# A change to a kernel

A Trainium2 kernel in raw Bass. Each change is traced through the code before it is run; then its result is given, and at the end why.

## The inputs

From the reference program:

~~~python
D_MODEL = 1024
BATCH = 1
SEQ = 256
DEPTH = 2
DEC_BATCH = 1
DEC_SEQ = 1024
PAST_LEN = 256
GRID_W = 64
N_HEADS = 8
QK_NOPE = 64
QK_ROPE = 32
QK_DIM = QK_NOPE + QK_ROPE
V_HEAD = 64
Q_LORA = 384
KV_LORA = 256
CONV_CH = 512
CONV_K = 3
FNET_GROUPS = 4
N_EXPERTS = 16
EXPERT_FF = 512
CAPACITY_FACTOR = 2
ROPE_THETA = 10000.0
EPS = 1e-6
Q_BLOCK = 128
IN0_COLS = Q_LORA + KV_LORA + QK_ROPE + 3 * CONV_CH
MIX0_OUT = N_HEADS * V_HEAD + CONV_CH
kernel_name = 'hybrid_mla_shortconv_fnet_ec_diffusion_step'
_drawn_inputs = setup_inputs
def setup_inputs(seed: int = 0) -> dict:
    key = jax.random.key(seed)
    ks = iter(jax.random.split(key, 40))
    f32 = jnp.float32
    def nrm(shape, scale):
        return jax.random.normal(next(ks), shape, f32) * scale
    def gain(n):
        return 1.0 + 0.05 * jax.random.normal(next(ks), (n,), f32)
    inp = {}
    inp['x_prompt'] = nrm((BATCH, SEQ, D_MODEL), 1.0)
    inp['x_sample'] = nrm((DEC_BATCH, DEC_SEQ, D_MODEL), 1.0)
    inp['c'] = nrm((DEC_BATCH, D_MODEL), 1.0)
    inp['cache_c_kv_l0'] = nrm((DEC_BATCH, PAST_LEN, KV_LORA), 1.0)
    inp['cache_k_rope_l0'] = nrm((DEC_BATCH, PAST_LEN, QK_ROPE), 1.0)
    inp['c_ctx'] = nrm((D_MODEL,), 1.0)
    inp['norm1_l0'] = gain(D_MODEL)
    inp['norm2_l0'] = gain(D_MODEL)
    inp['w_mod_l0'] = nrm((D_MODEL, 6 * D_MODEL), D_MODEL ** -0.5)
    inp['b_mod_l0'] = nrm((6 * D_MODEL,), 0.02)
    inp['w_in_l0'] = nrm((D_MODEL, IN0_COLS), D_MODEL ** -0.5)
    inp['q_a_norm_l0'] = gain(Q_LORA)
    inp['w_q_up_l0'] = nrm((Q_LORA, N_HEADS * QK_DIM), Q_LORA ** -0.5)
    inp['q_norm_l0'] = gain(QK_DIM)
    inp['kv_a_norm_l0'] = gain(KV_LORA)
    inp['w_kv_up_l0'] = nrm((KV_LORA, N_HEADS * (QK_NOPE + V_HEAD)), KV_LORA ** -0.5)
    inp['k_norm_l0'] = gain(QK_DIM)
    inp['conv_w_l0'] = nrm((CONV_K, CONV_CH), CONV_K ** -0.5)
    inp['w_o_l0'] = nrm((MIX0_OUT, D_MODEL), MIX0_OUT ** -0.5)
    inp['w_router_l0'] = nrm((D_MODEL, N_EXPERTS), D_MODEL ** -0.5)
    inp['w_gate_l0'] = nrm((N_EXPERTS, D_MODEL, EXPERT_FF), D_MODEL ** -0.5)
    inp['w_up_l0'] = nrm((N_EXPERTS, D_MODEL, EXPERT_FF), D_MODEL ** -0.5)
    inp['w_down_l0'] = nrm((N_EXPERTS, EXPERT_FF, D_MODEL), EXPERT_FF ** -0.5)
    inp['norm1_l1'] = gain(D_MODEL)
    inp['norm2_l1'] = gain(D_MODEL)
    inp['w_mod_l1'] = nrm((D_MODEL, 6 * D_MODEL), D_MODEL ** -0.5)
    inp['b_mod_l1'] = nrm((6 * D_MODEL,), 0.02)
    inp['w_f_l1'] = nrm((D_MODEL, D_MODEL), D_MODEL ** -0.5)
    inp['w_router_l1'] = nrm((D_MODEL, N_EXPERTS), D_MODEL ** -0.5)
    inp['w_gate_l1'] = nrm((N_EXPERTS, D_MODEL, EXPERT_FF), D_MODEL ** -0.5)
    inp['w_up_l1'] = nrm((N_EXPERTS, D_MODEL, EXPERT_FF), D_MODEL ** -0.5)
    inp['w_down_l1'] = nrm((N_EXPERTS, EXPERT_FF, D_MODEL), EXPERT_FF ** -0.5)
    return inp
def setup_inputs(seed=0):
    import zlib
    import numpy as np
    out = dict(_drawn_inputs(seed))
    spreads = {}
    factors = {'cache_c_kv_l0': 3.856,
     'cache_k_rope_l0': 6.15,
     'q_a_norm_l0': 5.23,
     'q_norm_l0': 8.0,
     'k_norm_l0': 7.612,
     'b_mod_l1': 2.693,
     'norm1_l1': 2.677,
     'norm2_l1': 3.282}
    for name, (base, spread) in spreads.items():
        noise = np.random.default_rng([zlib.crc32(name.encode()), seed]).standard_normal(out[name].shape)
        drawn = base * np.exp(spread * noise) if base else spread * noise
        out[name] = __import__('jax').numpy.asarray(drawn.astype(out[name].dtype))
    for name, factor in factors.items():
        out[name] = (out[name] * factor).astype(out[name].dtype)
    return out
~~~

## The kernel

This version passes the check below. Parts that the changes do not touch are left out, as marked.

~~~python
from contextlib import ExitStack, contextmanager
import numpy as np
import concourse.bass as bass
from concourse import mybir
F32 = mybir.dt.float32
F32R = mybir.dt.float32r
U32 = mybir.dt.uint32
ALU = mybir.AluOpType
ACT = mybir.ActivationFunctionType
AX = mybir.AxisListType
P = 128
D = 1024
KD = D // P
# ... lines 14 to 18 left out
HEADS, NOPE, ROPE, VH = 8, 64, 32, 64
# ... lines 20 to 25 left out
NE, FF = 16, 512
# ... lines 27 to 36 left out
BANK = 512
class Chain:
    def __init__(self, eng, sem):
        self.eng, self.sem, self.base, self.n = eng, sem, 0, 0
    def add(self, instruction):
        instruction.then_inc(self.sem, 1)
        self.n += 1
    def settle(self):
        self.eng.wait_ge(self.sem, self.base + self.n)
    def link(self, instruction):
        self.add(instruction)
        self.settle()
    @contextmanager
    def over(self, count, per):
        start = self.base + self.n
        with self.eng.Fori(0, count) as i:
            self.base, self.n = start + i * per, 0
            yield i
            assert self.n == per, f"{self.n} links in the loop, {per} said"
        self.base, self.n = start + count * per, 0
class Lasting:
    def __init__(self, s):
        self.ident = s.sb("ident", [P, P])
        self.cond, self.gains = s.sb("cond", [P, KD, 2]), s.sb("gains", [P, 3, KD])
        self.scale1, self.shift1 = s.sb("scale1", [P, 2, KD]), s.sb("shift1", [P, 2, KD])
        self.scale2, self.shift2 = ([s.sb(f"{name}_l{layer}", [P, 2, KD]) for layer in range(2)] for name in ("scale2", "shift2"))
        self.at_s, self.at_p = s.sb("at_s", [P, NE], U32), s.sb("at_p", [CAP_P, NE], U32)
        self.g_s = s.sb("g_s", [P, NE])
        self.partner = s.sb("partner", [P, 1 + ST // 2], U32)
        self.at_p4, self.g_p4 = s.sb("at_p4", [P, NE // 4], U32), s.sb("g_p4", [P, NE // 4])
def wait(eng, sem, value):
    if not isinstance(value, int) or value > 0:
        eng.wait_ge(sem, value)
def turns(eng, count, body, ch=None, per=0):
# ... lines 71 to 74 left out
class Stage:
    ended = []
    def __init__(self, nc, name, outermost=False):
        self.nc, self.name, self.stack, self.own, self.outermost = nc, name, ExitStack(), [], outermost
# ... lines 79 to 91 left out
    def sb(self, name, shape, dt=F32, **where):
        return self.stack.enter_context(self.nc.sbuf_tensor(f"{self.name}_{name}", shape, dt, **where))
    def ps(self, name, banks=1):
        return self.stack.enter_context(self.nc.psum_tensor(f"{self.name}_{name}", [P, banks * BANK], F32))
    def sem(self, name):
        self.own.append(self.nc.alloc_semaphore(f"{self.name}_{name}"))
        return self.own[-1]
    def sems(self, name, n):
# ... lines 100 to 107 stand in the diff
        self.w_in, self.bias_in = s.sems("w_mod_in", buffers), s.sems("mod_bias_in", 2)
# ... lines 109 to 115 stand in the diff
    def wants_columns(group):
# ... lines 117 to 123 stand in the diff
        if i < len(self.groups):
            layer, g = self.groups[i]
            if i < 2:
                sp.wait_ge(self.zeroed, 1 + len(self.bias))
            else:
                sp.wait_ge(self.rows_ready, i - 1)
            for q in range(self.Q):
                lo = g * self.WIDE + q * BANK
                sp.dma_start(self.bias[i % 2][self.R * q:self.R * q + 2, :],
                             self.t[f"b_mod_l{layer}"][lo:lo + BANK].partition_broadcast(2)).then_inc(self.bias_in[i % 2], 16)
    def store(self, sp, i):
        layer, g = self.groups[i]
        sp.wait_ge(self.rows_ready, i + 1)
        for q in range(self.Q):
            lo = g * self.WIDE + q * BANK
            sp.dma_start(self.t[f"mod_rows_l{layer}"][:, lo:lo + BANK], self.rows[i % 2][self.R * q:self.R * q + 2, :]).then_inc(self.rows_out[i % 2], 16)
    def clear(self, dve):
# ... lines 141 to 148 stand in the diff
                pe.wait_ge(self.zeroed, 1 + len(self.bias))
            wait(pe, self.rows_ready, i)
            wait(pe, self.columns, self.turns_before(i))
        for q in range(self.Q):
            last = pe.matmul(self.bank[self.R * q:self.R * q + 2, :], self.per.cond[:, k, :], self.w[b][:, q * BANK:(q + 1) * BANK],
                             start=(k == 0), stop=(k == KD - 1), skip_group_check=True)
        last.then_inc(self.w_used, 1)
    def turn(self, pe, i):
        if self.wants_columns(self.groups[i]):
            pe.wait_ge(self.rows_ready, i + 1)
            for j in range(BANK // P):
# ... lines 160 to 166 stand in the diff
        dve.tensor_tensor(self.rows[i % 2][:], self.bank, self.bias[i % 2][:], ALU.add).then_inc(self.rows_ready, 1)
    def keep_columns(self, dve, i):
        if not self.wants_columns(self.groups[i]):
            return
        layer, g = self.groups[i]
        per = self.per
        blocks = self.bank.rearrange("p (j q r) -> p r q j", j=BANK // P, q=self.Q)
# ... lines 174 to 177 left out
        dve.wait_ge(self.turned, self.turns_before(i + 1))
        for c in range(2):
            if (layer, g) == (0, 0):
                dve.tensor_copy(pairs(per.shift1[:, c, :]), piece(c, 0))
                last = dve.scalar_tensor_tensor(out=pairs(per.scale1[:, c, :]), in0=piece(c, 2), scalar=1.0, in1=pairs(per.gains[:, 0, :]),
                                                op0=ALU.add, op1=ALU.mult)
            elif g == 1:
                last = dve.tensor_copy(pairs(per.shift2[layer][:, c, :]), piece(c, 2))
            else:
                last = dve.scalar_tensor_tensor(out=pairs(per.scale2[layer][:, c, :]), in0=piece(c, 0), scalar=1.0,
                                                in1=pairs(per.gains[:, 1 + layer, :]), op0=ALU.add, op1=ALU.mult)
        last.then_inc(self.columns, 1)
def projections(nc, t, per, room):
# ... lines 191 to 195 left out
    with Stage(nc, "proj") as s:
# ... lines 197 to 218 left out
        turn = s.sb("turn", [P, 4, HEADS, ROPE // 2])
# ... lines 220 to 231 left out
        mod = Modulation(s, t, per, [(0, 0)], up[:, 0:BANK], len(w_mod), w_mod, 1)
        mod_tp = up[:, BANK:2 * BANK]
        rows_in, turned, silu_done, spread = s.sem("rows_in"), s.sem("turned"), s.sem("silu_done"), s.sem("spread")
        w_lat_in, w_up_in, w_part_in = s.sem("w_lat_in"), s.sem("w_up_in"), s.sems("w_part_in", 3)
        gains_in, conv_in, rope_in, lat_in = s.sem("gains_in"), s.sem("conv_in"), s.sem("rope_in"), s.sem("lat_in")
        x_in = s.sems("x_in", 2)
        ms_ready, x_ready, h_ready = s.sem("ms_ready"), s.sem("x_ready"), s.sem("h_ready")
        tp_full, tp_free = s.sems("tp_full", 2), s.sems("tp_free", 2)
# ... lines 240 to 248 left out
        taps_full, taps_kept, mixed, conv_out = s.sem("taps_full"), s.sem("taps_kept"), s.sem("mixed"), s.sems("conv_out", 2)
# ... lines 250 to 283 left out
        with nc.Block() as block:
            @block.sync
            def _(sp):
                sp.dma_start(cond_rows[:], t["cond"]).then_inc(rows_in, 16)
# ... lines 288 to 356 left out
            def _(pool):
                for n in range(NT):
                    if n == 2:
                        mod.load_bias(pool, 0)
                    wait(pool, x_ready, n - 1)
                    pool.dma_start(x_t[n % 2][:], t["x"][n * P:(n + 1) * P, :]).then_inc(x_in[n % 2], 16)
            @block.tensor
            def _(pe):
# ... lines 365 to 492 left out
            def _(act):
                ch = Chain(act, a_chain)
                def x_square(n):
# ... lines 496 to 498 left out
                    act.activation(rstd[:], ms[:], ACT.Sqrt, bias=eps[:], scale=1.0 / D).then_inc(ms_ready, 1)
                def latent_squares(n):
# ... lines 501 to 503 left out
                    act.activation(lrstd[:, 0:1], lms[:, 0:1], ACT.Sqrt, bias=eps[:], scale=1.0 / QL).then_inc(lms_ready, 1)
                    act.activation(lrstd[:, 1:2], lms[:, 1:2], ACT.Sqrt, bias=eps[:], scale=1.0 / KVL).then_inc(lms_ready, 1)
# ... lines 506 to 522 left out
                def query_root(n):
                    act.wait_ge(q_sum, n + 1)
                    act.activation(q_ms[:, 1, :], q_ms[:, 0, :], ACT.Sqrt, bias=eps[:], scale=1.0 / QK).then_inc(q_ms_ready, 1)
                def key_root(n):
                    act.wait_ge(k_sum, kv_uses[n] + 1)
                    act.activation(k_ms[:, 1, :], k_ms[:, 0, :], ACT.Sqrt, bias=eps[:], scale=1.0 / QK).then_inc(k_ms_ready, 1)
# ... lines 529 to 572 left out
            def _(dve):
                ch = Chain(dve, v_chain)
                def normalise_x(n):
                    dve.wait_ge(ms_ready, n + 1)
                    ch.link(dve.reciprocal(rstd[:], rstd[:]))
                    dve.tensor_scalar(xh[:], x_t[n % 2][:], rstd[:], None, ALU.mult).then_inc(x_ready, 1)
                def modulate(n):
                    c, dst = (0 if n < PT else 1), h_t[n // 2 % 2][:, :, (n % 2) * P:(n % 2 + 1) * P]
                    for b in range(2):
                        dve.wait_ge(tp_full[b], tp_uses["x", n] + 1)
                        rows = slice(4 * b, 4 * b + 4)
                        dve.tensor_tensor(dst[:, rows, :], tp[b][:].rearrange("p (k c) -> p k c", k=4),
                                          per.scale1[:, c, rows].unsqueeze(2).broadcast_to([P, 4, P]), ALU.mult).then_inc(tp_free[b], 1)
# ... lines 586 to 588 left out
                def compress(n):
# ... lines 590 to 594 left out
                    dve.scalar_tensor_tensor(out=dst[:, 0:QL], in0=lp[:, 0:QL], scalar=lrstd[:, 0:1], in1=lat_gain[:, 0:QL],
                                             op0=ALU.mult, op1=ALU.mult).then_inc(lat_ready, 1)
                    dve.scalar_tensor_tensor(out=dst[:, QL:QL + KVL], in0=lp[:, BANK:BANK + KVL], scalar=lrstd[:, 1:2],
                                             in1=lat_gain[:, QL:QL + KVL], op0=ALU.mult, op1=ALU.mult).then_inc(lat_ready, 1)
# ... lines 599 to 610 left out
                def gate(n):
# ... lines 612 to 616 left out
                    dve.tensor_tensor(here[:, :, 1:PAIR + 1], cv[1 - n % 2][:].rearrange("p (j c) -> p j c", j=JH), u_sb[:], ALU.mult).then_inc(c_kept, 1)
# ... lines 618 to 639 left out
                def convolve(p, half):
                    dve.wait_ge(b_kept, 2 * p + half + 1)
                    dve.tensor_tensor(region(p, half), region(p, half), gate_b[:, p % 2, half * JH:(half + 1) * JH, :], ALU.mult).then_inc(mixed, 1)
                def sums(sq, ready_in, value, out, ready):
# ... lines 644 to 649 left out
                def normalise_heads(src, dst, ms_, n, gain, freed, ready):
# ... lines 651 to 664 left out
                    dve.tensor_tensor(pair[:, :, :, 0], turn[:, 0, :, :], turn[:, 1, :, :], ALU.subtract).then_inc(ready, 1)
                    dve.tensor_tensor(pair[:, :, :, 1], turn[:, 2, :, :], turn[:, 3, :, :], ALU.add).then_inc(ready, 1)
# ... lines 667 to 684 left out
                dve.wait_ge(mod.columns, 1)
# ... lines 686 to 727 left out
def attention(nc, t, per, room):
# ... lines 729 to 733 left out
    with Stage(nc, "attn") as s:
        q_p, keys_p, keys_s = room.q_p[0:QK], room.keys_p[0:QK], s.sb("keys_s", [QK, HEADS, K])
        vals_p, vals_s = s.sb("vals_p", [P, PT, HEADS * VH]), s.sb("vals_s", [P, ST + CT, HEADS * VH])
        q_s = [s.sb(f"q_s{u}", [QK, HEADS * P]) for u in range(2)]
        pr = [s.sb(f"pr{b}", [P, K]) for b in range(2)]
        pr_t = [s.sb(f"pr_t{b}", [P, K]) for b in range(4)]
        least = s.sb("least", [P, len(SPANS)])
        neg, total, inv = ([s.sb(f"{name}{b}", [P, 2]) for b in range(2)] for name in ("neg", "total", "inv"))
# ... lines 742 to 748 stand in the diff
        t_full, v_kept, a_kept = s.sem("t_full"), s.sem("v_kept"), s.sem("a_kept")
        o_full, o_kept, chain = s.sem("o_full"), s.sem("o_kept"), s.sem("chain")
        def context(n):
            return n < HEADS
        def through(n, for_context, for_latent):
            return for_context * min(n + 1, HEADS) + for_latent * max(n + 1 - HEADS, 0)
        def banks_through(n):
            return through(n, 1, len(SPANS))
        def group(p):
# ... lines 758 to 768 stand in the diff
            def _(sp):
                sp.dma_start(vals_p[:], t["v"][0:SEQ, :].rearrange("(m p) c -> p m c", p=P)).then_inc(vp_in, 16)
                def query(tile):
                    n = PT + tile
# ... lines 773 to 779 left out
                for i in range(2):
                    mod.load_bias(sp, i)
                for n in range(mod.NB):
                    mod.load(sp, n)
# ... lines 784 to 793 left out
                for n in range(SLOTS_N + 2):
                    if n == SLOTS_N - HEADS:
                        room.load_output_weights(sp, t)
                        sp.wait_ge(o_out[0], 48)
                        room.load_first(sp, t)
# ... lines 799 to 805 stand in the diff
                        store(group(n // 2 - 1))
                    tile, h = divmod(n + 2 - HEADS, HEADS)
                    if h == HEADS - 1 and 0 <= tile < ST - 2:
                        sp.wait_ge(s_full, banks_through(n + 2))
                        query(tile + 2)
                for u in range(2):
                    sp.wait_ge(mod.rows_out[u], 16 * mod.Q * ((len(mod.groups) + 1 - u) // 2))
                sp.wait_ge(o_out[0], 16 * (O_GROUPS // 2 + 1))
                sp.wait_ge(o_out[1], 16 * (O_GROUPS // 2 + 1))
            @block.tensor
            def _(pe):
                def scores(n):
# ... lines 818 to 829 left out
                    for k, (lo, hi) in enumerate(SPANS):
                        if context(n - 2):
                            pe.wait_ge(v_kept, through(n - 2, 1, 2))
                        elif k < 2:
# ... lines 834 to 837 left out
                def turn(n):
# ... lines 839 to 851 left out
                def mix(p):
# ... lines 853 to 865 left out
                    for m in range(count):
                        for side in range(2):
                            n = 2 * p + side
                            h = n % HEADS
                            last = pe.matmul(o_ps[VH * side:VH * (side + 1), base:base + width], vals[:, m, h * VH:(h + 1) * VH],
                                             pr_t[n % 4][:, m * width:(m + 1) * width], start=(m == 0), stop=(m == count - 1), skip_group_check=True)
# ... lines 872 to 874 left out
                for n in range(SLOTS_N + 2):
                    if n < SLOTS_N:
                        turn(n)
                    if n >= 2 and n % 2 == 0:
                        mix(n // 2 - 1)
# ... lines 880 to 889 stand in the diff
                    b = n % 2
                    act.wait_ge(neg_ready, n + 1)
                    wait(act, t_full, banks_through(n - 2))
                    if context(n):
                        for a in range(PT):
                            cols = slice(a * SEQ, (a + 1) * SEQ)
                            act.activation(pr[b][:, cols], sc[b][:, cols], ACT.Exp, bias=neg[b][:, a:a + 1], scale=-1.0,
                                           accum_out=total[b][:, a:a + 1]).then_inc(p_ready, 1)
                    else:
                        act.activation(pr[b][:], sc[b][:, 0:K], ACT.Exp, bias=neg[b][:, 0:1], scale=-1.0, accum_out=total[b][:, 0:1]).then_inc(p_ready, 1)
# ... lines 900 to 930 left out
            @block.vector
            def _(dve):
                ch = Chain(dve, chain)
                def guard(n):
# ... lines 935 to 942 left out
                    ch.settle()
# ... lines 944 to 958 left out
                mod.clear(dve)
# ... lines 960 to 962 left out
                for n in range(SLOTS_N):
                    keep(n)
                    if n + 1 < SLOTS_N:
                        invert(n + 1)
                    for task, m in mod_tasks(n - 1):
# ... lines 968 to 975 stand in the diff
    R, Q = 32, 4
    FIRST_P, ALL, JOINT = 64, 64 + NE, 14
    ROUNDS = CAP_S // 8
    TILES, CONDITION = (4, 4, 2), (1, 1, 0)
    ROWS = R + NE
    BANK_OF = (0, 1, 1)
    def __init__(self, s, t, per, layer, banks, tp, reverse):
        self.t, self.per, self.layer, self.banks, self.tp, self.reverse = t, per, layer, banks, tp, reverse
        self.w_r, self.w_rs, self.bias = s.sb("w_r", [P, KD, NE]), s.sb("w_rs", [P, 2, KD, NE]), s.sb("bias", [P, 2])
        self.lg_sb = [s.sb(f"lg_sb{b}", [P, BANK]) for b in range(2)]
        logits_s, logits_p = s.sb("logits_s", [P, ST, self.R]), s.sb("logits_p", [P, PT, self.R])
        self.pads = (logits_s, logits_p)
        self.halves = logits_s[:].rearrange("p (j h) r -> p j h r", h=2)
        self.logits = {1: logits_s[:, :, 0:NE], 0: logits_p[:, :, 0:NE]}
        self.top = {1: s.sb("top_s", [P, ST]), 0: s.sb("top_p", [P, PT])}
        self.den = {1: s.sb("den_s", [P, ST]), 0: s.sb("den_p", [P, PT])}
        rows = self.ROWS
        self.aff, self.left = s.sb("aff", [rows, DEC // 2]), s.sb("left", [self.ALL, DEC // 2])
        self.best, self.at = s.sb("best", [self.ALL, CAP_S + CAP_P]), s.sb("at", [self.ALL, CAP_S + CAP_P], U32)
        self.prompts, self.chosen = slice(self.FIRST_P, self.ALL), slice(8 * self.JOINT, 8 * self.JOINT + CAP_P)
        self.at_pf, self.lists = s.sb("at_pf", [self.ALL, CAP_P]), s.sb("lists", [rows, 3, CAP_S])
        self.merge, self.later, self.moved = s.sb("merge", [P, 4, rows]), s.sb("later", [P, NE]), s.sb("moved", [P, NE])
        self.w_r_in, self.prepared, self.bias_full, self.bias_kept = s.sem("w_r_in"), s.sem("prepared"), s.sem("bias_full"), s.sem("bias_kept")
        self.lg_full, self.lg_kept, self.turned, self.read = s.sems("lg_full", 2), s.sems("lg_kept", 2), s.sems("turned", 2), s.sems("read", 2)
        self.shifted, self.raised, self.aff_ready = s.sems("shifted", 2), s.sems("raised", 2), s.sems("aff_ready", 2)
        self.tables_ready, self.near_kept, self.lists_ready, self.columns_full = s.sem("tables_ready"), s.sem("near_kept"), s.sem("lists_ready"), s.sem("columns_full")
# ... lines 1002 to 1005 left out
    def load(self, sp):
        sp.dma_start(self.w_r[:], self.t[f"w_router_l{self.layer}"].rearrange("(k p) e -> p k e", p=P)).then_inc(self.w_r_in, 16)
    def make_bias(self, pe):
        pe.wait_ge(self.w_r_in, 16)
        pe.wait_ge(self.prepared, 3)
        for c in range(2):
            for k in range(KD):
                last = pe.matmul(self.banks[0][0:NE, c:c + 1], self.w_r[:, k, :], self.per.shift2[self.layer][:, c, k:k + 1], start=(k == 0), stop=(k == KD - 1))
# ... lines 1014 to 1030 left out
    def turn_affinities(self, pe, c):
# ... lines 1032 to 1037 left out
        else:
            pe.wait_ge(self.read[1], 2)
            for n in range(PT):
                last = pe.matmul(self.banks[1][self.prompts, n * P:(n + 1) * P], self.logits[0][:, n, :], self.per.ident[:], start=True, stop=True,
                                 skip_group_check=True)
            last.then_inc(self.turned[1], 1)
    def turn_lists(self, pe):
        per, rows = self.per, self.ROWS
# ... lines 1046 to 1056 left out
    def keep_bias(self, act):
        act.wait_ge(self.bias_full, 1)
        act.wait_ge(self.prepared, 3)
        act.activation(self.bias[0:NE, :], self.banks[0][0:NE, 0:2], ACT.Copy).then_inc(self.bias_kept, 1)
        act.wait_ge(self.bias_kept, 1)
    def keep_batch(self, act, b):
# ... lines 1063 to 1065 left out
        act.activation(self.lg_sb[u][:, 0:n], self.banks[u][:, 0:n], ACT.Identity, bias=self.bias[:, c:c + 1]).then_inc(self.lg_kept[u], 1)
# ... lines 1067 to 1076 left out
        for bank in self.banks:
            last = dve.memset(bank, 0.0)
        last.then_inc(self.prepared, 1)
    def prepare_tables(self, dve):
# ... lines 1081 to 1084 left out
        for c in range(2):
            dve.tensor_tensor(self.w_rs[:, c, :, :], self.w_r[:], self.per.scale2[self.layer][:, c, :].unsqueeze(2).broadcast_to([P, KD, NE]),
                              ALU.mult).then_inc(self.prepared, 1)
# ... lines 1088 to 1100 left out
    def divide(self, dve, ch, c):
# ... lines 1102 to 1104 left out
        dve.tensor_tensor(self.logits[c], self.logits[c], self.spread(c, self.den[c]), ALU.mult).then_inc(self.aff_ready[c], 1)
# ... lines 1106 to 1138 left out
        rows = slice(0, self.ROWS)
# ... lines 1140 to 1145 left out
        per, rows, merge, later, moved = self.per, self.ROWS, self.merge, self.later, self.moved
# ... lines 1147 to 1151 left out
        ch.add(dve.scalar_tensor_tensor(out=moved[:], in0=place_2, scalar=float(DEC // 2), in1=place, op0=ALU.add, op1=ALU.subtract))
# ... lines 1153 to 1160 left out
        per = self.per
# ... lines 1162 to 1164 left out
class Room:
    HALF = KD // 2
    def __init__(self, s):
        self.parts = [s.sb("room_a", [P, self.HALF, D])]
        flat = self.parts[0][:].rearrange("p k d -> p (k d)")
        self.halves = [flat[:, 0:2 * D], flat[:, 2 * D:4 * D]]
        self.q_p = self.halves[0].rearrange("p (a c) -> p a c", a=PT)
        self.keys_p = self.halves[1].rearrange("p (h k) -> p h k", h=HEADS)
        self.w_o_in, self.first_in = s.sem("w_o_in"), s.sem("first_in")
# ... lines 1174 to 1183 left out
        rows = slice(SEQ, SEQ + P)
        sp.dma_start(self.first[:, 0:KD // 2, :].rearrange("p k c -> p (k c)"), t["attn"][rows, :]).then_inc(self.first_in, 16)
        sp.dma_start(self.first[:, KD // 2:KD, :], t["conv"].rearrange("j p n -> p j n")[:, :, rows]).then_inc(self.first_in, 16)
def output_and_choice(nc, t, per, room, weights):
    ORDER = list(range(PT, NT)) + list(range(PT))
    with Stage(nc, "mix0") as s:
# ... lines 1190 to 1206 left out
        raw_in, fold_done, chan_in = s.sems("raw_in", 2), s.sem("fold_done"), s.sem("chan_in")
        w_full, w_kept, w_out = s.sem("w_full"), s.sem("w_kept"), s.sems("w_out", 4)
        w_products = list(mixing_weight_products(t["w_f_mixed"], t["w_f_mid"], folded, cos_c[:], sin_c[:], odd_c[:], alt_c[:]))
        N_W = len(w_products)
        gate_in, a_in, x_in = s.sem("gate_in"), s.sems("a_in", 2), s.sems("x_in", 2)
        full, gated, y_ready, y_out = s.sem("full"), s.sem("gated"), s.sem("y_ready"), s.sems("y_out", 2)
        ms_ready, xh_ready, xh_out, inverted = s.sem("ms_ready"), s.sem("xh_ready"), s.sems("xh_out", 2), s.sem("inverted")
# ... lines 1214 to 1223 left out
        with nc.Block() as block:
            @block.sync
            def _(sp):
# ... lines 1227 to 1272 left out
            def _(pool):
                for n, (dst, _) in enumerate(w_products):
                    pool.wait_ge(w_kept, n + 1)
                    pool.dma_start(dst, stage[n % 4][0:dst.shape[0], :]).then_inc(w_out[n % 4], 16)
                for u in range(2):
                    pool.wait_ge(xh_out[u], 16 * NT // 2)
                choice.fetch_first(pool, weights)
                for u in range(4):
                    pool.wait_ge(w_out[u], 16 * ((N_W + 3 - u) // 4))
            @block.tensor
            def _(pe):
# ... lines 1284 to 1294 left out
                def turn(m):
# ... lines 1296 to 1348 left out
            def _(act):
                ch = Chain(act, a_chain)
                act.wait_ge(chain, 1)
                def square(m):
# ... lines 1353 to 1356 left out
                    act.activation(rt[u][:], ms[u][:], ACT.Sqrt, bias=eps[:], scale=1.0 / D).then_inc(ms_ready, 1)
# ... lines 1358 to 1370 left out
                def scaled(m):
# ... lines 1372 to 1401 left out
            def _(dve):
# ... lines 1403 to 1406 left out
                def residual(m):
# ... lines 1408 to 1411 left out
                    dve.tensor_tensor(y_t[u][:], acc[u][:], gate[:, condition(m), :], ALU.mult).then_inc(gated, 1)
# ... lines 1413 to 1415 left out
                def normalise(m):
# ... lines 1417 to 1421 left out
                    dve.tensor_scalar(xh[u], y_t[u][:], rt[u][:], None, ALU.mult).then_inc(xh_ready, 1)
# ... lines 1423 to 1472 left out
class Buffers:
    DOWN = 4
    def __init__(self, s):
        self.gate, self.up = ([s.sb(f"{m}{u}", [P, KD, FF], side="right") for u in range(2)] for m in ("w_gate", "w_up"))
        self.down = [s.sb(f"w_down{u}", [P, KF, D], side="right") for u in range(self.DOWN)]
        flat = {name: x.rearrange("p k f -> p (k f)") for name, x in
                (("g0", self.gate[0][:]), ("g1", self.gate[1][:]), ("u0", self.up[0][:]), ("u1", self.up[1][:]),
                 ("d0", self.down[0][:]), ("d1", self.down[1][:]), ("d2", self.down[2][:]), ("d3", self.down[3][:]))}
        self.flat = flat
        kp, ks, hp, hs, j = SEQ // 2 + 1, DEC // 2 + 1, SEQ // 2, DEC // 2, ST // 2
        self.cos_s = flat["g1"][:, 0:j * ks].rearrange("p (j k) -> p j k", j=j)
        self.norm_g = flat["g1"][:, 2052:2052 + D]
        self.sin_s = flat["u1"][:, 0:j * hs].rearrange("p (j k) -> p j k", j=j)
        self.scale = flat["u1"][:, 2048:2048 + 2 * D].rearrange("p (c e) -> p c e", c=2)
        self.cos_p, self.sin_p = flat["g0"][:, 2580:2580 + kp], flat["g0"][:, 2709:2709 + hp]
        self.edge_n = [flat["g0"][0:2, 3869:3869 + kp], flat["u0"][0:2, 2560:2560 + ks]]
        self.tables_in = s.sem("tables_in")
        self.TABLES = 16 * 8
# ... lines 1491 to 1500 left out
class Weights:
    DOWN = Buffers.DOWN
    def __init__(self, s, t, layer, buffers):
        self.buffers, self.gate, self.up, self.down = buffers, buffers.gate, buffers.up, buffers.down
        self.gate_up_in, self.down_in = s.sems("gate_up_in", 2), s.sems("down_in", self.DOWN)
        self.xp_first, self.xs_first = self.down[3][:, 1, :], self.down[3][:, 2, :]
        self.xp_first_in, self.xs_first_in = s.sem("xp_first_in"), s.sem("xs_first_in")
        self.gate_d, self.up_d = (t[f"{m}_l{layer}"].rearrange("e (k p) f -> p (e k) f", p=P) for m in ("w_gate", "w_up"))
        self.down_d = t[f"w_down_l{layer}"].rearrange("e (k p) d -> p (e k) d", p=P)
# ... lines 1510 to 1517 left out
def experts(nc, t, per, layer, weights, room=None):
    BATCH = 4
    NB = NE // BATCH
    HALF_K = KD // 2
    wg, wu, wd, wgu_in, wd_in = weights.gate, weights.up, weights.down, weights.gate_up_in, weights.down_in
    with Stage(nc, f"experts{layer}") as s:
# ... lines 1524 to 1536 left out
        gate_in, xs_in, xp_in = s.sem("gate_in"), s.sems("xs_in", 2), s.sem("xp_in")
# ... lines 1538 to 1544 left out
        sums = [gu[0], gu[1], tp[0], tp[1]]
        token_in, rows_in, place_ready, places_ready = s.sem("token_in"), s.sem("rows_in"), s.sem("place_ready"), s.sem("places_ready")
        sums_full, rows_ready, rows_out = s.sem("sums_full"), s.sem("rows_ready"), s.sem("rows_out")
# ... lines 1548 to 1554 left out
        with nc.Block() as block:
            @block.sync
            def _(sp):
                for c in range(2):
                    sp.dma_start(gate[:, c, :], t[f"mod_rows_l{layer}"][c, 5 * D:6 * D].partition_broadcast(P)).then_inc(gate_in, 16)
# ... lines 1560 to 1596 left out
                for n in range(PT):
                    sp.wait_ge(rows_ready, 2 * (n + 1))
# ... lines 1599 to 1601 left out
            def _(pool):
                def fetch_prompt(b):
                    pool.wait_ge(tp_full, prompt_turns(b - 1, 1) + 1)
                    pool.indirect_dma_start(xp[:], None, t["xh"][0], bass.IndirectOffsetOnAxis(per.at_p4[:, b:b + 1], 0)).then_inc(xp_in, 16)
                def fetch_sample(e):
                    if e >= 2:
                        pool.wait_ge(tp_full, sample_turns(e - 2, 1) + 1)
                    pool.indirect_dma_start(xs[e % 2][:], None, t["xh"][1], bass.IndirectOffsetOnAxis(per.at_s[:, e:e + 1], 0)).then_inc(xs_in[e % 2], 16)
                def scatter_sample(e):
                    pool.wait_ge(ys_ready, 2 * e + 2)
                    wait(pool, ys_out, 16 * e)
                    pool.indirect_dma_start(t["x1"][1], bass.IndirectOffsetOnAxis(per.at_s[:, e:e + 1], 0), ys[e % 2][:], None,
                                            compute_op=ALU.add).then_inc(ys_out, 16)
                def scatter_prompt(e):
                    b, i = divmod(e, BATCH)
                    pool.wait_ge(yp_ready, 2 * b + 2)
                    wait(pool, yp_out, 16 * e)
                    pool.indirect_dma_start(t["x1"][0], bass.IndirectOffsetOnAxis(per.at_p[:, e:e + 1], 0), yp[i * CAP_P:(i + 1) * CAP_P, :], None,
                                            compute_op=ALU.add).then_inc(yp_out, 16)
                fetch_sample(1)
                for e in range(NE):
                    if e % BATCH == 0 and e + BATCH < NE:
                        fetch_prompt(e // BATCH + 1)
                    if e + 2 < NE:
                        fetch_sample(e + 2)
                    if BATCH - 1 <= e < NE - 1:
                        scatter_prompt(e - BATCH + 1)
                    scatter_sample(e)
                pool.wait_ge(ys_out, 16 * NE)
                pool.wait_ge(yp_out, 16 * (NE - BATCH))
            @block.tensor
            def _(pe):
# ... lines 1634 to 1684 left out
                def add_up_rows():
                    pe.wait_ge(places_ready, 1)
                    pe.wait_ge(yp_ready, 2 * NB)
# ... lines 1688 to 1714 left out
            def _(act):
                for e in range(NE):
                    for j in range(KF):
                        act.wait_ge(gu_full, KF * e + j + 1)
                        wait(act, hid_ready, KF * e + j - 1)
                        act.activation(act_sb[j % 2][:], gu[j % 2][:, 0:SLOTS], ACT.Silu).then_inc(silu_ready, 1)
            @block.vector
            def _(dve):
# ... lines 1723 to 1725 left out
                def hidden(e, j):
                    dve.wait_ge(silu_ready, KF * e + j + 1)
                    dve.tensor_tensor(hid[e % BATCH][:, j, :], act_sb[j % 2][:], gu[j % 2][:, SLOTS:2 * SLOTS], ALU.mult).then_inc(hid_ready, 1)
                def modulate_prompt(b, half):
                    n, lo, hi = prompt_turns(b, half), HALF_K * half, HALF_K * (half + 1)
                    dve.wait_ge(tp_full, n + 1)
                    dve.tensor_tensor(hp_t[:, lo:hi, :], tp[n % 2][:].rearrange("p (k c) -> p k c", c=P), spread(scale, 0, lo, hi, P),
                                      ALU.mult).then_inc(tp_kept, 1)
# ... lines 1734 to 1738 left out
                def modulate_sample(e, half):
# ... lines 1740 to 1742 left out
                    dve.tensor_tensor(dst, tp[n % 2][:].rearrange("p (k c) -> p k c", c=P), spread(scale, 1, lo, hi, P),
                                      ALU.mult).then_inc(tp_kept, 1)
                    dve.wait_ge(tp_kept, n + 1)
                    dve.tensor_tensor(dst, dst, spread(shift, 1, lo, hi, P), ALU.add).then_inc(hs_ready, 1)
                def rows_prompt(b, half):
# ... lines 1748 to 1750 left out
                    dve.scalar_tensor_tensor(out=yp[:, cols], in0=dp[half][:], scalar=per.g_p4[:, b:b + 1], in1=gate[:, 0, cols],
                                             op0=ALU.mult, op1=ALU.mult).then_inc(yp_ready, 1)
# ... lines 1753 to 1794 left out
def fourier_and_choice(nc, t, per, weights):
# ... lines 1796 to 1801 left out
    with Stage(nc, "mix1") as s:
        buffers = weights.buffers
# ... lines 1804 to 1806 left out
        def part(name, lo, count, rows=P):
# ... lines 1808 to 1833 left out
        def bank(n):
# ... lines 1835 to 1853 left out
        def columns(x):
# ... lines 1855 to 1884 left out
        with nc.Block() as block:
            @block.sync
            def _(sp):
# ... lines 1888 to 1917 left out
            def _(pool):
                for q in ORDER:
                    pool.indirect_dma_start(x_b[:, q, :], None, t["x2"][min(q, 1)], bass.IndirectOffsetOnAxis(partner[:, q:q + 1], 0)).then_inc(far_in[q], 16)
                for i, q in enumerate(ORDER):
                    at = bass.IndirectOffsetOnAxis(partner[:, q:q + 1], 0)
                    pool.wait_ge(y_ready, i + 1)
                    pool.indirect_dma_start(t["y"][min(q, 1)], at, x_b[:, q, :], None).then_inc(y_far, 16)
                    pool.wait_ge(xh_ready, 2 * i + 2)
                    pool.indirect_dma_start(t["xh"][min(q, 1)], at, xh[i % 2][1], None).then_inc(xh_far[i % 2], 16)
                pool.wait_ge(y_far, 16 * PAIRS)
                for u in range(2):
                    pool.wait_ge(xh_far[u], 16 * ((PAIRS + 1 - u) // 2))
                    pool.wait_ge(xh_out[u], 16 * ((PAIRS + 1 - u) // 2))
                choice.fetch_first(pool, weights)
            @block.tensor
            def _(pe):
# ... lines 1934 to 1938 left out
                def middle(c, lo, hi):
                    use, k = middle_use(c), KP + HS if c else HP
                    wait(pe, eo_kept, use - 1)
                    for g in range(lo, hi):
                        for half in range(2):
                            e = slice(half * BANK, (half + 1) * BANK)
                            stationary, moving = (p_t[:, g, k:k + 1], w[0][:, g, e]) if g < GROUPS else (p_mid[:, k:k + 1], w_mid[:, e])
                            last = pe.matmul(eo[use % 2][0][32 * half:32 * half + 1, :], stationary, moving, start=(g == 0), stop=(g == GROUPS),
                                             skip_group_check=True)
# ... lines 1948 to 1965 left out
                def turn(i, side):
# ... lines 1967 to 1979 left out
                for j in range(ST // 2):
# ... lines 1981 to 1986 left out
                    if j == 0:
                        pe.wait_ge(edge_ready, 2)
                        for g in range(GROUPS):
                            last = pe.matmul(bank(2 * GROUPS - 1)[:, 2 * g:2 * g + 2], edge[:, 1, channels(g)], per.ident[0:2, 0:2], start=True, stop=True,
                                             skip_group_check=True)
# ... lines 1992 to 2048 left out
            def _(act):
# ... lines 2050 to 2131 left out
            def _(dve):
# ... lines 2133 to 2284 left out
def _trunk(nc, t):
    with Stage(nc, "all", True) as s:
        per = Lasting(s)
        ident_in = s.sem("ident_in")
        s.clear_ended()
        with nc.Block() as block:
            @block.sync
            def _(sp):
                sp.dma_start(per.ident[:], t["ident"]).then_inc(ident_in, 16)
                sp.dma_start(per.partner[:], t["partner"]).then_inc(ident_in, 16)
                sp.wait_ge(ident_in, 32)
        layer_0 = dict(t, mod_rows=t["mod_rows_l0"], x1=(t["x_prompt_1"], t["x_sample_1"]))
        layer_1 = dict(t, mod_rows=t["mod_rows_l1"], x2=layer_0["x1"], x1=t["y"])
        with Stage(nc, "shared") as shared:
            with Stage(nc, "layer0") as u:
                room = Room(u)
                projections(nc, layer_0, per, room)
                with Stage(nc, "rest0") as r:
                    room.extend(r)
                    attention(nc, t, per, room)
                    with Stage(nc, "weights0") as v:
                        buffers = Buffers(shared)
# ... lines 2307 to 2380 left out
~~~

## The check

Each version is built for the chip and then run in the instruction-level simulator with its race detector on. The run must end, and the outputs must be finite and agree with the reference within bounds. A version can fail by a data race, a semaphore race, a deadlock, NaN or inf, wrong values, a read of memory that it has not written, or a refusal by the build. The simulator fills memory that was never written with NaN and refuses most reads of bytes that still belong to an earlier tile.

## Change 1, to the kernel above

~~~diff
--- before.py
+++ after.py
@@ -100,8 +100,10 @@
         return [self.sem(f"{name}{k}") for k in range(n)]
 class Modulation:
     WIDE, Q, R = 2048, 4, 32
-    def __init__(self, s, t, per, groups, bank, buffers, w=None, rows=2):
+    def __init__(self, s, t, per, groups, bank, buffers, w=None, rows=2, summed=()):
         self.t, self.per, self.groups, self.bank, self.NB = t, per, groups, bank, buffers
+        self.summed = list(summed)
+        self.stepped = [i for i in range(len(groups)) if i not in self.summed]
         self.w = w or [s.sb(f"w_mod{b}", [P, self.WIDE])[:] for b in range(buffers)]
         self.bias = [s.sb(f"mod_bias{u}", [P, BANK]) for u in range(rows)]
         self.rows = [s.sb(f"mod_rows{u}", [P, BANK]) for u in range(rows)]
@@ -109,7 +111,48 @@
         self.w_used, self.rows_ready, self.rows_out = s.sem("w_mod_used"), s.sem("mod_rows_ready"), s.sems("mod_rows_out", 2)
         self.zeroed, self.full = s.sem("mod_zeroed"), s.sem("mod_full")
         self.turned, self.columns = s.sem("mod_turned"), s.sem("mod_columns")
-        self.steps = KD * len(groups)
+        self.steps = KD * len(self.stepped)
+        if self.summed:
+            self.ws = [s.sb(f"w_sum{b}", [P, self.WIDE]) for b in range(2)]
+            self.sums = [s.sb(f"mod_sum{c}", [P, self.WIDE]) for c in range(2)]
+            self.pick = s.sb("mod_pick", [P, 2, 2])
+            self.ws_in, self.sum_chain, self.sums_used = s.sems("w_sum_in", 2), s.sem("mod_sum_chain"), s.sem("mod_sums_used")
+            self.picked = s.sem("mod_picked")
+    def load_sum(self, pool, n):
+        if n < KD * len(self.summed):
+            (layer, g), k, b = self.groups[self.summed[n // KD]], n % KD, n % 2
+            pool.dma_start(self.ws[b][:], self.t[f"w_mod_l{layer}"][k * P:(k + 1) * P, g * self.WIDE:(g + 1) * self.WIDE]).then_inc(self.ws_in[b], 16)
+    def add_up(self, pool):
+        ch = Chain(pool, self.sum_chain)
+        for n in range(2):
+            self.load_sum(pool, n)
+        for n in range(KD * len(self.summed)):
+            j, k, b = n // KD, n % KD, n % 2
+            pool.wait_ge(self.ws_in[b], 16 * (n // 2 + 1))
+            if k == 0:
+                wait(pool, self.sums_used, j)
+            for c in range(2):
+                scalar = self.per.cond[:, k, c:c + 1]
+                if k == 0:
+                    ch.add(pool.tensor_scalar(self.sums[c][:], self.ws[b][:], scalar, None, ALU.mult))
+                else:
+                    ch.add(pool.scalar_tensor_tensor(out=self.sums[c][:], in0=self.ws[b][:], scalar=scalar, in1=self.sums[c][:],
+                                                     op0=ALU.mult, op1=ALU.add))
+            ch.settle()
+            self.load_sum(pool, n + 2)
+    def reduce(self, pe, i):
+        j = self.summed.index(i)
+        pe.wait_ge(self.sum_chain, 2 * KD * (j + 1))
+        if j == 0:
+            pe.wait_ge(self.zeroed, 1 + len(self.bias))
+            pe.wait_ge(self.picked, 2)
+        wait(pe, self.rows_ready, i)
+        wait(pe, self.columns, self.turns_before(i))
+        for c in range(2):
+            for q in range(self.Q):
+                last = pe.matmul(self.bank[self.R * q:self.R * q + 2, :], self.pick[:, c, :], self.sums[c][:, q * BANK:(q + 1) * BANK],
+                                 start=(c == 0), stop=(c == 1), skip_group_check=True)
+        last.then_inc(self.sums_used, 1)
     def turns_before(self, i):
         return sum(1 for group in self.groups[:i] if self.wants_columns(group))
     @staticmethod
@@ -117,7 +160,7 @@
         return group != (1, 0)
     def load(self, sp, n):
         if n < self.steps:
-            (layer, g), k, b = self.groups[n // KD], n % KD, n % self.NB
+            (layer, g), k, b = self.groups[self.stepped[n // KD]], n % KD, n % self.NB
             wait(sp, self.w_used, n - self.NB + 1)
             sp.dma_start(self.w[b], self.t[f"w_mod_l{layer}"][k * P:(k + 1) * P, g * self.WIDE:(g + 1) * self.WIDE]).then_inc(self.w_in[b], 16)
     def load_bias(self, sp, i):
@@ -141,8 +184,13 @@
         dve.memset(self.bank, 0.0).then_inc(self.zeroed, 1)
         for u in range(len(self.bias)):
             dve.memset(self.bias[u][:], 0.0).then_inc(self.zeroed, 1)
+        if self.summed:
+            for c in range(2):
+                for m in range(2):
+                    last = dve.memset(self.pick[:, c, m:m + 1], 1.0 if c == m else 0.0)
+                last.then_inc(self.picked, 1)
     def step(self, pe, n):
-        i, k, b = n // KD, n % KD, n % self.NB
+        i, k, b = self.stepped[n // KD], n % KD, n % self.NB
         pe.wait_ge(self.w_in[b], 16 * (n // self.NB + 1))
         if k == 0:
             if i == 0:
@@ -160,7 +208,10 @@
                 last = pe.transpose(self.bank[:, j * P:(j + 1) * P], self.rows[i % 2][:, j * P:(j + 1) * P], self.per.ident[:])
             last.then_inc(self.turned, 1)
     def add_bias(self, dve, i):
-        dve.wait_ge(self.w_used, KD * (i + 1))
+        if i in self.summed:
+            dve.wait_ge(self.sums_used, self.summed.index(i) + 1)
+        else:
+            dve.wait_ge(self.w_used, KD * (self.stepped.index(i) + 1))
         dve.wait_ge(self.bias_in[i % 2], 16 * self.Q * (i // 2 + 1))
         if i >= 2:
             dve.wait_ge(self.rows_out[i % 2], 16 * self.Q * (i // 2))
@@ -742,7 +793,7 @@
         o_sb = [s.sb(f"o_sb{u}", [P, BANK]) for u in range(2)]
         sc = [s.ps(f"sc{b}", len(SPANS)) for b in range(2)]
         o_ps = s.ps("o")
-        mod = Modulation(s, t, per, [(0, 1), (0, 2), (1, 0), (1, 1), (1, 2)], s.ps("mod")[:], 4)
+        mod = Modulation(s, t, per, [(0, 1), (0, 2), (1, 0), (1, 1), (1, 2)], s.ps("mod")[:], 2, summed=(1, 2, 3, 4))
         vp_in, ks_in, vs_in = s.sem("vp_in"), s.sem("ks_in"), s.sem("vs_in")
         qs_in, o_out = s.sems("qs_in", 2), s.sems("o_out", 2)
         s_full, neg_ready, p_ready, inv_ready, p_scaled = s.sem("s_full"), s.sem("neg_ready"), s.sem("p_ready"), s.sem("inv_ready"), s.sem("p_scaled")
@@ -758,11 +809,16 @@
             return p // 2 if p < HEADS // 2 else p // (HEADS // 2) + 1
         def last_pair(g):
             return 2 * g + 1 if g < 2 else (g - 1) * (HEADS // 2) + HEADS // 2 - 1
+        REDUCED_AT = {23: 1, 38: 2, 53: 3, 69: 4}
         def mod_tasks(n):
-            i, k = divmod((n - HEADS) // 2, KD // 2 + 1)
-            if n < HEADS or n % 2 == 0 or i >= len(mod.groups):
+            k = (n - HEADS) // 2
+            if n in REDUCED_AT:
+                return [("reduce", REDUCED_AT[n])]
+            if n - 2 in REDUCED_AT:
+                return [("turn", REDUCED_AT[n - 2])]
+            if n < HEADS or n % 2 == 0 or k > KD // 2:
                 return []
-            return [("step", KD * i + 2 * k), ("step", KD * i + 2 * k + 1)] if k < KD // 2 else [("turn", i)]
+            return [("step", 2 * k), ("step", 2 * k + 1)] if k < KD // 2 else [("turn", 0)]
         s.clear_ended()
         with nc.Block() as block:
             @block.sync
@@ -799,7 +855,7 @@
                     for task, m in mod_tasks(n):
                         if task == "step":
                             mod.load(sp, m + mod.NB)
-                        else:
+                        elif task == "turn":
                             mod.store(sp, m)
                             mod.load_bias(sp, m + 2)
                     if n >= 2 and n % 2 == 0 and n // 2 - 1 == last_pair(group(n // 2 - 1)):
@@ -880,10 +936,15 @@
                     for task, m in mod_tasks(n):
                         if task == "step":
                             mod.step(pe, m)
+                        elif task == "reduce":
+                            mod.reduce(pe, m)
                         else:
                             mod.turn(pe, m)
                     if n + 2 < SLOTS_N:
                         scores(n + 2)
+            @block.gpsimd
+            def _(pool):
+                mod.add_up(pool)
             @block.scalar
             def _(act):
                 def exp(n):
@@ -968,8 +1029,10 @@
                         if task == "turn":
                             mod.keep_columns(dve, m)
                     for task, m in mod_tasks(n):
-                        if task == "step" and m % KD == KD - 1:
-                            mod.add_bias(dve, m // KD)
+                        if task == "step" and m == KD - 1:
+                            mod.add_bias(dve, 0)
+                        elif task == "reduce":
+                            mod.add_bias(dve, m)
                     if n + 2 < SLOTS_N:
                         guard(n + 2)
 class Choice:
~~~

### Trace

1. The diff, in order.
- `__init__`: adds `summed` and `stepped`; `steps` becomes 8 × the stepped groups; new `ws` (2 × 8 KiB per partition), `sums` (2 × 8 KiB), `pick` (16 B) and semaphores `ws_in[2]`, `sum_chain`, `sums_used`, `picked`.
- `load_sum`, `add_up`: a Pool stream that loads w_mod blocks and accumulates them into `sums`.
- `reduce`: PE matmuls of `pick` against `sums` into the mod bank.
- `load`, `step`: group index taken through `stepped`.
- `clear`: memsets `pick`.
- `add_bias`: waits on `sums_used` or `w_used`.
- attention: NB 4 to 2, `summed=(1, 2, 3, 4)`, new `mod_tasks` with `REDUCED_AT`.
- SP, PE and DVE loops: the new task name; a gpsimd block.

2. `add_up`, buffers. Loads 0 and 1 fill `ws[0]` and `ws[1]`. At n=0 the Pool waits `ws_in[0]` ≥ 16, multiplies into `sums[0]` and `sums[1]`, settles at 2, then issues load 2 into `ws[0]`. At n=9 (j=1, k=1) it waits `ws_in[1]` ≥ 16·5=80; loads 1, 3, 5, 7, 9 give 80. At n=31 it waits 16·16=256, and loads 32 and 33 are dropped by `n < KD * len(self.summed)`. Can a load overwrite a block still being read? `ch.settle()` stands before each `load_sum(pool, n + 2)`, and only one load per semaphore is in flight. The accumulate reads `sums[c]` written one round earlier, also after a settle. All operands are SBUF, which GpSimd may access.

3. Reuse of `sums`. After group j the chain stands at 16(j+1), and PE waits `2 * KD * (j + 1)`: 16, 32, 48, 64. Does Pool start the next group too soon? At n=8 it waits `sums_used` ≥ 1, which the last of eight matmuls raises; PE matmuls complete in program order by the Trainium skill's TensorE page. This closes.

4. `reduce`, values. `pick[:, c, m]` is 1 only for c==m, so row c of each 32-row block receives the partition sum of `sums[c]`, and the other row gets zero. Outer c, inner q: each quadrant sees start at c=0, then an add at c=1. The skill's PSUM page clears bits per bank × quadrant, so the q=1 start does not clear quadrant 0. `pick` is written by DVE and `picked` reaches 2, one increment on the last memset of each c. That increment follows the second memset only; the first memset of the pair is earlier on the same DVE queue, which the skill describes as strict FIFO with a pipeline flush between ops. PE reads it first at slot 23, after `rows_ready` ≥ 1 from later DVE work, so it is ordered.

5. Mod bank. Does `reduce(i)` overwrite a bank still being read? It waits `rows_ready` ≥ i and `columns` ≥ `turns_before(i)`: for i=1, 1; i=2, 2; i=3, 2 because (1, 0) wants none; i=4, 3. Reads by `add_bias` and `keep_columns` of earlier groups are thereby finished.

6. `load` with NB=2: loads 0 and 1 first. Step m brings load m+2, which waits `w_used` ≥ m+1; step m precedes it on PE. `add_bias(0)` waits 8·1=8, exactly the eight steps. Slots 9, 11, 13, 15 step, and slot 17 has k=(17-8)//2=4, giving turn 0. No cycle appears.

7. New schedule, every engine.
- Reduce at 23, 38, 53, 69 for groups 1, 2, 3, 4.
- `n - 2 in REDUCED_AT` gives turns at 25, 40, 55, 71.
- SP and PE act on `mod_tasks(n)`. `store` at 25, 40, 55, 71 follows `add_bias` at 23, 38, 53, 69. `rows_out` for group 4 needs 128 on side 0: stores 0 and 2, done at 17 and 40.
- DVE does `keep_columns` from `mod_tasks(n - 1)`: slots 18, 26, 41, 56 and 72.

Question: does DVE reach slot 72?

8. SLOTS_N's own line is left out, but the printed uses fix it: `context(n)` is n < 8, one slot per head, then ST = 1024/128 = 8 sample tiles of 8 heads, giving 8+64=72. The pairs number 36, so `group(35)` = 35//4+1 = 9, ten groups, in line with the `O_GROUPS // 2 + 1` waits. DVE runs `for n in range(SLOTS_N)`, n = 0..71, so its last query for a turn is `mod_tasks(70)`. 70 is not in `REDUCED_AT`, nor is 68; k=31 exceeds 4, so the list is empty. The turn at 71 is never acted on by DVE. The hunk runs from `guard(n + 2)` straight to `class Choice:`, so nothing follows the loop. Before the change, turn 4 fell at n = 8+2·24+1 = 57 and was kept at 58.

9. What is lost. Group 4 is (1, 2); `wants_columns` is true for it, and `keep_columns` takes the else branch, writing `per.scale2[1]`. No other printed line writes that tensor: group (0, 2) writes `scale2[0]`, and g == 1 writes `shift2`. Does anything hang on the missing `columns` increment? The count stays at 3, and no later `reduce` waits for 4. PE's turn 4 increments `turned`, which nobody awaits; SP's final `rows_out` waits are met by stores 0 to 4. So attention ends normally.

10. The reader. In layer 1 `prepare_tables` runs `dve.tensor_tensor(self.w_rs[:, c, :, :], self.w_r[:], self.per.scale2[self.layer][:, c, :]...` with layer 1. `scale2_l1` lives in `Lasting`, the outermost stage, allocated first, so its bytes are not an earlier tensor's: they are the simulator's NaN fill. The product in `w_rs` depends on these bytes, and so do the router's logits and the expert scale.

11. Space. Growth is 32 KiB of `ws` and `sums` less 16 KiB from NB 4 to 2, net 16 KiB. Room's extension is in left-out lines, so the total cannot be formed. The sums visible in attention (about 146 KiB before, 162 KiB after, besides Room and Lasting) leave room under about 208 KiB. The Trainium skill does not forbid the Pool scalar ops used.

12. Weighing. The Pool accumulation, PSUM order and semaphores close. The certain fault, on every schedule, is the final `keep_columns(4)` falling at slot 72, one past DVE's last. `scale2_l1` is then read unwritten in layer 1, where its bytes are the NaN fill and not another tile's. The forecast is NaN on the way, with a report of an unwritten read as the near alternative.

Verdict before the run: it produces NaN or inf (chance of passing: 4 in 100).

### Result

The version was refused by the build.

~~~text
ValueError: I-5160: Engine Pool is invalid for TensorScalarPtr instruction. Must be DVE. A scalar_tensor_tensor runs only on the Vector engine (DVE), and the compiler refuses the program. Use nc.vector.scalar_tensor_tensor
  line 2367, in _trunk: attention(nc, t, per, room)
  line 945, in attention: @block.gpsimd
  line 947, in _: mod.add_up(pool)
  line 139, in add_up: ch.add(pool.scalar_tensor_tensor(out=self.sums[c][:], in0=self.ws[b][:], scalar=scalar, in1=self.sums[c][:],
~~~

## Trying a fix

The message refuses `pool.scalar_tensor_tensor` in `add_up`: that form runs only on the Vector engine. The traceback leads from `attention` through the added gpsimd block to this call. At n=0 the branch k == 0 built two `tensor_scalar` calls; n=1 takes the else branch and stops. The change's accumulation line set it off. The Pool needs a product and a separate add, with a settle between them. The product needs a place: `self.w[0]` and `self.w[1]` are free once `w_used` reaches `self.steps` = 8, so no space is added. A group then raises `sum_chain` by 2 + 7·4 = 30, not 16, and `reduce` must wait for that. Step 8's fault is mended too: reduction 4 moves to slot 67, turn to 69, `keep_columns` to 70.

~~~diff
--- before.py
+++ after.py
@@ -132,16 +132,18 @@
             if k == 0:
                 wait(pool, self.sums_used, j)
+            if n == 1:
+                pool.wait_ge(self.w_used, self.steps)
             for c in range(2):
-                scalar = self.per.cond[:, k, c:c + 1]
-                if k == 0:
-                    ch.add(pool.tensor_scalar(self.sums[c][:], self.ws[b][:], scalar, None, ALU.mult))
-                else:
-                    ch.add(pool.scalar_tensor_tensor(out=self.sums[c][:], in0=self.ws[b][:], scalar=scalar, in1=self.sums[c][:],
-                                                     op0=ALU.mult, op1=ALU.add))
+                product = self.sums[c][:] if k == 0 else self.w[c]
+                ch.add(pool.tensor_scalar(product, self.ws[b][:], self.per.cond[:, k, c:c + 1], None, ALU.mult))
+            if k > 0:
+                ch.settle()
+                for c in range(2):
+                    ch.add(pool.tensor_tensor(self.sums[c][:], self.sums[c][:], self.w[c], ALU.add))
             ch.settle()
             self.load_sum(pool, n + 2)
     def reduce(self, pe, i):
         j = self.summed.index(i)
-        pe.wait_ge(self.sum_chain, 2 * KD * (j + 1))
+        pe.wait_ge(self.sum_chain, (4 * KD - 2) * (j + 1))
         if j == 0:
             pe.wait_ge(self.zeroed, 1 + len(self.bias))
@@ -810,5 +812,5 @@
         def last_pair(g):
             return 2 * g + 1 if g < 2 else (g - 1) * (HEADS // 2) + HEADS // 2 - 1
-        REDUCED_AT = {23: 1, 38: 2, 53: 3, 69: 4}
+        REDUCED_AT = {23: 1, 38: 2, 53: 3, 67: 4}
         def mod_tasks(n):
             k = (n - HEADS) // 2
~~~

Every Pool call is now a `tensor_scalar`, a form that the failing build accepted at n=0, or a `tensor_tensor`. The counts are 30, 60, 90 and 120. PE's steps need nothing of the Pool, so the wait for 8 closes no cycle, and it orders all reads of `w` before the Pool's writes. DVE keeps group 4 at slot 70, inside its loop. What remains is a later build check on the Pool's `tensor_scalar`, or a fault in left-out lines. Chance of passing: 80 in 100.

The patched version passed the check.

The pass confirms that the split accumulation builds, and that with waits for 30 counts per group the run ends and its outputs agree with the reference within bounds; it was not run on a chip. The patch cures the refusal. It gives up an overlap: from n=1 the Pool waits for all eight steps, which the borrowed `w` needs. "Every Pool call" holds for compute only, as `load_sum` calls `pool.dma_start`. No run tested the move to 67 alone.

## Why change 1 failed

The rule that decides the case comes from the message: a `scalar_tensor_tensor` runs only on the Vector engine. It depends on neither data nor order, so the refusal falls while the program is being built. Before the change the kernel's printed uses of this instruction were all on `dve`, and the printed lines of attention had no Pool block.

The slot of `keep_columns` has a rule of its own: a turn at slot n is kept at n + 1, which must still be inside DVE's loop. Before the change the last turn was at 57.

The trace in hindsight. Step 2 left a gap, step 11 passed over it, and step 12 wrongly counted the Pool accumulation as closed on that ground, so its forecast of NaN presumed a program that the build never makes. Step 2 checked the memory of the operands ("All operands are SBUF, which GpSimd may access") and not whether Pool may issue the instruction. Step 11 closed with "does not forbid the Pool scalar ops used", which is not evidence that the build accepts them on Pool. The printed code gave the cue: every other printed `scalar_tensor_tensor` is on `dve`. Knowing the builder's rule would then have settled it.

The second fault, of steps 8 to 10, was not run alone, since the refusal came before any program existed. It is likely real if SLOTS_N is 72, as step 8 infers: `69: 4` puts the turn at 71 and its `keep_columns` at slot 72, past the DVE loop. The patched version does not have it: `67: 4` puts the turn at 69 and the columns at 70.

To carry over. When a change puts a compute instruction on another engine, check that the engine can issue that very instruction, as well as reach its operands' memory; here the fused `scalar_tensor_tensor` is refused on Pool while `tensor_scalar` and `tensor_tensor` are accepted.
